# Moving two of the query projection tiles from the background mixer generator into the opening projection loop

A Trainium2 kernel in Tile, reviewed for correctness before it was run.

## The reference

~~~python
import math
import jax, jax.numpy as jnp
from jax import lax
import numpy as np
D_MODEL = 1024
BATCH = 1
SEQ = 512
DEPTH = 1
DEC_BATCH = 8
DEC_SEQ = 1
PAST_LEN = 4096
PAGE_SIZE = 128
PLE_DIM = 256
GDN_HEADS = 8
GDN_DK = 64
GDN_DV = 64
GDN_WIDTH = GDN_HEADS * GDN_DV
GDN_QK_DIM = GDN_HEADS * GDN_DK
CONV_WIDTH = 4
CONV_DIM = 2 * GDN_QK_DIM + GDN_WIDTH
GDN_CHUNK = 64
MLA_HEADS = 8
MLA_NOPE = 64
MLA_ROPE = 32
MLA_VDIM = 64
MLA_QK = MLA_NOPE + MLA_ROPE
MLA_WIDTH = MLA_HEADS * MLA_VDIM
Q_LORA = 384
KV_LORA = 256
ROPE_THETA = 10000.0
ATTN_SCALE = MLA_QK ** -0.5
Q_BLOCK = 128
MIX_WIDTH = GDN_WIDTH + MLA_WIDTH
D_FF = -(-8 * D_MODEL // (3 * 256)) * 256
IN_SPLITS = (CONV_DIM, CONV_DIM + GDN_HEADS, CONV_DIM + 2 * GDN_HEADS,
             CONV_DIM + 2 * GDN_HEADS + GDN_WIDTH,
             CONV_DIM + 2 * GDN_HEADS + GDN_WIDTH + Q_LORA)
IN_DIM = IN_SPLITS[-1] + KV_LORA + MLA_ROPE
EPS = 1e-6
kernel_name = 'hybrid_gdn_mla_parallel_heads_step'
def rmsnorm(x, g):
    xf = x.astype(jnp.float32)
    y = xf * lax.rsqrt(jnp.mean(xf * xf, axis=-1, keepdims=True) + EPS)
    return (y * g.astype(jnp.float32)).astype(x.dtype)
def l2norm(x):
    xf = x.astype(jnp.float32)
    return xf * lax.rsqrt(jnp.sum(xf * xf, axis=-1, keepdims=True) + EPS)
def rope_tables(pos):
    half = MLA_ROPE // 2
    inv_freq = ROPE_THETA ** (-jnp.arange(half, dtype=jnp.float32) / half)
    ang = pos.astype(jnp.float32)[:, None] * inv_freq[None, :]
    return jnp.cos(ang), jnp.sin(ang)
def apply_rope(x, cos, sin):
    extra = x.ndim - 3
    c = cos.reshape(cos.shape[:1] + (1,) * extra + cos.shape[1:])
    s = sin.reshape(sin.shape[:1] + (1,) * extra + sin.shape[1:])
    xf = x.astype(jnp.float32)
    half = MLA_ROPE // 2
    x1, x2 = xf[..., :half], xf[..., half:]
    return jnp.concatenate([x1 * c - x2 * s, x1 * s + x2 * c], axis=-1).astype(x.dtype)
def split_in(z):
    return jnp.split(z, list(IN_SPLITS), axis=-1)
def causal_conv(ext, w):
    s = ext.shape[1] - (CONV_WIDTH - 1)
    y = ext[:, 0:s] * w[0]
    for j in range(1, CONV_WIDTH):
        y = y + ext[:, j:j + s] * w[j]
    return jax.nn.silu(y)
def gdn_prep(conv_out, a, b, a_log, dt_bias):
    bsz, s, _ = conv_out.shape
    q = l2norm(conv_out[..., :GDN_QK_DIM].reshape(bsz, s, GDN_HEADS, GDN_DK)) * (GDN_DK ** -0.5)
    k = l2norm(conv_out[..., GDN_QK_DIM:2 * GDN_QK_DIM].reshape(bsz, s, GDN_HEADS, GDN_DK))
    v = conv_out[..., 2 * GDN_QK_DIM:].reshape(bsz, s, GDN_HEADS, GDN_DV).astype(jnp.float32)
    g = -jnp.exp(a_log.astype(jnp.float32)) * jax.nn.softplus(a.astype(jnp.float32) + dt_bias.astype(jnp.float32))
    beta = jax.nn.sigmoid(b.astype(jnp.float32))
    return q, k, v, g, beta
def gdn_chunked(q, k, v, g, beta):
    bsz, s, h, dk = k.shape
    dv = v.shape[-1]
    c = GDN_CHUNK
    n = s // c
    def to_chunks(t):
        return jnp.moveaxis(t.reshape((bsz, n, c, h) + t.shape[3:]), 3, 1)
    q, k, v, g, beta = [to_chunks(t) for t in (q, k, v, g, beta)]
    gc = jnp.cumsum(g, axis=-1)
    tril = jnp.tril(jnp.ones((c, c), bool))
    strict = jnp.tril(jnp.ones((c, c), bool), -1)
    decay = jnp.exp(jnp.where(tril, gc[..., :, None] - gc[..., None, :], -jnp.inf))
    kb = k * beta[..., None]
    vb = v * beta[..., None]
    a_mat = jnp.where(strict, jnp.einsum('bhncd,bhnsd->bhncs', kb, k) * decay, 0.0)
    eye = jnp.eye(c, dtype=jnp.float32)
    t_inv = lax.linalg.triangular_solve(a_mat + eye, jnp.broadcast_to(eye, a_mat.shape), left_side=True, lower=True)
    u = t_inv @ vb
    w = t_inv @ (kb * jnp.exp(gc)[..., None])
    qk = jnp.einsum('bhncd,bhnsd->bhncs', q, k) * decay
    xs = tuple(jnp.moveaxis(t, 2, 0) for t in (q, k, u, w, gc, qk))
    def step(state, inp):
        q_c, k_c, u_c, w_c, g_c, qk_c = inp
        v_new = u_c - jnp.einsum('bhcd,bhde->bhce', w_c, state)
        o = jnp.einsum('bhcd,bhde->bhce', q_c * jnp.exp(g_c)[..., None], state) + jnp.einsum('bhcs,bhse->bhce', qk_c, v_new)
        g_last = g_c[..., -1]
        state = state * jnp.exp(g_last)[..., None, None] + jnp.einsum(
            'bhcd,bhce->bhde', k_c * jnp.exp(g_last[..., None] - g_c)[..., None], v_new)
        return state, o
    s0 = jnp.zeros((bsz, h, dk, dv), jnp.float32)
    s_fin, o = lax.scan(step, s0, xs)
    o = jnp.moveaxis(o, 0, 2).reshape(bsz, h, s, dv).transpose(0, 2, 1, 3)
    return o, s_fin
def gdn_recurrent(q, k, v, g, beta, s0):
    xs = tuple(jnp.moveaxis(t, 1, 0) for t in (q, k, v, g, beta))
    def step(state, inp):
        q_t, k_t, v_t, g_t, b_t = inp
        state = state * jnp.exp(g_t)[..., None, None]
        delta = (v_t - jnp.einsum('bhd,bhde->bhe', k_t, state)) * b_t[..., None]
        state = state + jnp.einsum('bhd,bhe->bhde', k_t, delta)
        return state, jnp.einsum('bhd,bhde->bhe', q_t, state)
    s_fin, o = lax.scan(step, s0.astype(jnp.float32), xs)
    return jnp.moveaxis(o, 0, 1), s_fin
def gdn_output(o, z, g_out):
    bsz, s = o.shape[:2]
    gate = jax.nn.silu(z.astype(jnp.float32).reshape(bsz, s, GDN_HEADS, GDN_DV))
    return (rmsnorm(o, g_out) * gate).reshape(bsz, s, GDN_WIDTH)
def mla_project(qa, kva, cos, sin, g_q_a, w_q_b, g_q_nope, g_q_rope, g_kv_a, g_k_rope):
    bsz, s = qa.shape[:2]
    q = (rmsnorm(qa, g_q_a) @ w_q_b).reshape(bsz, s, MLA_HEADS, MLA_QK)
    q_nope = rmsnorm(q[..., :MLA_NOPE], g_q_nope)
    q_rope = apply_rope(rmsnorm(q[..., MLA_NOPE:], g_q_rope), cos, sin)
    c_kv = rmsnorm(kva[..., :KV_LORA], g_kv_a)
    k_rope = apply_rope(rmsnorm(kva[..., KV_LORA:], g_k_rope), cos, sin)
    return q_nope, q_rope, c_kv, k_rope
def mla_expand(c_kv, w_kv_b, g_k_nope):
    kv = (c_kv @ w_kv_b).reshape(c_kv.shape[:-1] + (MLA_HEADS, MLA_NOPE + MLA_VDIM))
    return rmsnorm(kv[..., :MLA_NOPE], g_k_nope), kv[..., MLA_NOPE:]
def mla_prompt_attention(q_nope, q_rope, k_nope, k_rope, v):
    bsz, s, h, _ = q_nope.shape
    nb = s // Q_BLOCK
    qn = jnp.moveaxis(q_nope.reshape(bsz, nb, Q_BLOCK, h, MLA_NOPE), 1, 0)
    qr = jnp.moveaxis(q_rope.reshape(bsz, nb, Q_BLOCK, h, MLA_ROPE), 1, 0)
    key_pos = jnp.arange(s)
    kn = k_nope.astype(jnp.float32)
    kr = k_rope.astype(jnp.float32)
    vf = v.astype(jnp.float32)
    def block(args):
        qn_b, qr_b, i = args
        sc = (jnp.einsum('bqhd,bkhd->bhqk', qn_b.astype(jnp.float32), kn)
              + jnp.einsum('bqhd,bkd->bhqk', qr_b.astype(jnp.float32), kr)) * ATTN_SCALE
        qpos = i * Q_BLOCK + jnp.arange(Q_BLOCK)
        sc = jnp.where(qpos[:, None] >= key_pos[None, :], sc, -jnp.inf)
        p = jax.nn.softmax(sc, axis=-1)
        return jnp.einsum('bhqk,bkhd->bqhd', p, vf)
    o = lax.map(block, (qn, qr, jnp.arange(nb)))
    return jnp.moveaxis(o, 0, 1).reshape(bsz, s, h * MLA_VDIM)
def mla_sample_attention(q_nope, q_rope, ckv_new, kr_new, ckv_pool, kr_pool, page_table, w_kv_b, g_k_nope):
    bsz, t, h, _ = q_nope.shape
    qn = q_nope.astype(jnp.float32)
    qr = q_rope.astype(jnp.float32)
    def scores(k_nope, k_rope):
        return (jnp.einsum('bqhd,bkhd->bhqk', qn, k_nope.astype(jnp.float32))
                + jnp.einsum('bqhd,bkd->bhqk', qr, k_rope.astype(jnp.float32))) * ATTN_SCALE
    kn, vv = mla_expand(ckv_new, w_kv_b, g_k_nope)
    causal = jnp.tril(jnp.ones((t, t), bool))
    sc = jnp.where(causal, scores(kn, kr_new), -jnp.inf)
    m = sc.max(axis=-1)
    p = jnp.exp(sc - m[..., None])
    l = p.sum(axis=-1)
    acc = jnp.einsum('bhqk,bkhd->bhqd', p, vv.astype(jnp.float32))
    def page_step(carry, pages):
        m, l, acc = carry
        kn_p, v_p = mla_expand(ckv_pool[pages], w_kv_b, g_k_nope)
        sc_p = scores(kn_p, kr_pool[pages])
        m_new = jnp.maximum(m, sc_p.max(axis=-1))
        alpha = jnp.exp(m - m_new)
        p_p = jnp.exp(sc_p - m_new[..., None])
        l = l * alpha + p_p.sum(axis=-1)
        acc = acc * alpha[..., None] + jnp.einsum('bhqk,bkhd->bhqd', p_p, v_p.astype(jnp.float32))
        return (m_new, l, acc), None
    (m, l, acc), _ = lax.scan(page_step, (m, l, acc), page_table.T)
    o = acc / l[..., None]
    return o.transpose(0, 2, 1, 3).reshape(bsz, t, h * MLA_VDIM)
def layer_tail(h, o_mix, p, w_o, g_ffn, w_ffn_gate, w_ffn_up, w_ffn_down, g_ple, w_ple_gate, w_ple_proj):
    h = h + o_mix.astype(h.dtype) @ w_o
    u = rmsnorm(h, g_ffn)
    h = h + (jax.nn.silu(u @ w_ffn_gate) * (u @ w_ffn_up)) @ w_ffn_down
    gate = jax.nn.sigmoid(rmsnorm(h, g_ple) @ w_ple_gate)
    return h + (p.astype(h.dtype) @ w_ple_proj) * gate
def setup_inputs(seed: int = 0) -> dict:
    key = jax.random.key(seed)
    k = jax.random.split(key, 32)
    def nrm(i, shape, scale):
        return jax.random.normal(k[i], shape, jnp.float32) * scale
    def gain(i, n):
        return 1.0 + 0.02 * jax.random.normal(k[i], (DEPTH, n), jnp.float32)
    n_pages = PAST_LEN // PAGE_SIZE
    n_used = DEC_BATCH * n_pages
    n_phys = n_used + (n_used + 3) // 4
    page_table = jax.random.permutation(k[6], n_phys)[:n_used].reshape(DEC_BATCH, n_pages).astype(jnp.int32)
    a_log = jnp.log(jax.random.uniform(k[12], (DEPTH, GDN_HEADS), jnp.float32, 1.0, 16.0))
    dt = jnp.exp(jax.random.uniform(k[13], (DEPTH, GDN_HEADS), jnp.float32, math.log(1e-3), math.log(1e-1)))
    dt_bias = dt + jnp.log(-jnp.expm1(-dt))
    return {
        'x_prompt': nrm(0, (BATCH, SEQ, D_MODEL), 1.0),
        'x_sample': nrm(1, (DEC_BATCH, DEC_SEQ, D_MODEL), 1.0),
        'cache_ckv': nrm(2, (DEPTH, n_phys, PAGE_SIZE, KV_LORA), 1.0),
        'cache_krope': nrm(3, (DEPTH, n_phys, PAGE_SIZE, MLA_ROPE), 1.0),
        'state_gdn': nrm(4, (DEPTH, DEC_BATCH, GDN_HEADS, GDN_DK, GDN_DV), 0.1),
        'state_conv': nrm(5, (DEPTH, DEC_BATCH, CONV_WIDTH - 1, CONV_DIM), 1.0),
        'page_table': page_table,
        'p_prompt': nrm(7, (DEPTH, BATCH, SEQ, PLE_DIM), 1.0),
        'p_sample': nrm(8, (DEPTH, DEC_BATCH, DEC_SEQ, PLE_DIM), 1.0),
        'g_attn': gain(9, D_MODEL),
        'w_in': nrm(10, (DEPTH, D_MODEL, IN_DIM), D_MODEL ** -0.5),
        'w_conv': nrm(11, (DEPTH, CONV_WIDTH, CONV_DIM), CONV_WIDTH ** -0.5),
        'gdn_a_log': a_log,
        'gdn_dt_bias': dt_bias,
        'g_gdn_out': gain(14, GDN_DV),
        'g_q_a': gain(15, Q_LORA),
        'w_q_b': nrm(16, (DEPTH, Q_LORA, MLA_HEADS * MLA_QK), Q_LORA ** -0.5),
        'g_q_nope': gain(17, MLA_NOPE),
        'g_q_rope': gain(18, MLA_ROPE),
        'g_kv_a': gain(19, KV_LORA),
        'g_k_rope': gain(20, MLA_ROPE),
        'w_kv_b': nrm(21, (DEPTH, KV_LORA, MLA_HEADS * (MLA_NOPE + MLA_VDIM)), KV_LORA ** -0.5),
        'g_k_nope': gain(22, MLA_NOPE),
        'w_o': nrm(23, (DEPTH, MIX_WIDTH, D_MODEL), MIX_WIDTH ** -0.5),
        'g_ffn': gain(24, D_MODEL),
        'w_ffn_gate': nrm(25, (DEPTH, D_MODEL, D_FF), D_MODEL ** -0.5),
        'w_ffn_up': nrm(26, (DEPTH, D_MODEL, D_FF), D_MODEL ** -0.5),
        'w_ffn_down': nrm(27, (DEPTH, D_FF, D_MODEL), D_FF ** -0.5),
        'g_ple': gain(28, D_MODEL),
        'w_ple_gate': nrm(29, (DEPTH, D_MODEL, D_MODEL), D_MODEL ** -0.5),
        'w_ple_proj': nrm(30, (DEPTH, PLE_DIM, D_MODEL), PLE_DIM ** -0.5),
    }
def reference(x_prompt, x_sample, cache_ckv, cache_krope, state_gdn, state_conv, page_table,
              p_prompt, p_sample, g_attn, w_in, w_conv, gdn_a_log, gdn_dt_bias, g_gdn_out,
              g_q_a, w_q_b, g_q_nope, g_q_rope, g_kv_a, g_k_rope, w_kv_b, g_k_nope, w_o,
              g_ffn, w_ffn_gate, w_ffn_up, w_ffn_down, g_ple, w_ple_gate, w_ple_proj):
    bp, seq, _ = x_prompt.shape
    bs, dec_seq, _ = x_sample.shape
    past = page_table.shape[1] * cache_ckv.shape[2]
    cos_p, sin_p = rope_tables(jnp.arange(seq))
    cos_s, sin_s = rope_tables(past + jnp.arange(dec_seq))
    hp, hs = x_prompt, x_sample
    ckv_p_l, kr_p_l, gdn_p_l, conv_p_l = [], [], [], []
    ckv_s_l, kr_s_l, gdn_s_l, conv_s_l = [], [], [], []
    for i in range(DEPTH):
        conv_in, a, b, z, qa, kva = split_in(rmsnorm(hp, g_attn[i]) @ w_in[i])
        ext = jnp.concatenate([jnp.zeros((bp, CONV_WIDTH - 1, CONV_DIM), conv_in.dtype), conv_in], axis=1)
        q, k, v, g, beta = gdn_prep(causal_conv(ext, w_conv[i]), a, b, gdn_a_log[i], gdn_dt_bias[i])
        o_g, s_fin = gdn_chunked(q, k, v, g, beta)
        o_gdn = gdn_output(o_g, z, g_gdn_out[i])
        q_nope, q_rope, ckv, kr = mla_project(qa, kva, cos_p, sin_p, g_q_a[i], w_q_b[i], g_q_nope[i],
                                              g_q_rope[i], g_kv_a[i], g_k_rope[i])
        k_nope, v_mla = mla_expand(ckv, w_kv_b[i], g_k_nope[i])
        o_mla = mla_prompt_attention(q_nope, q_rope, k_nope, kr, v_mla)
        hp = layer_tail(hp, jnp.concatenate([o_gdn, o_mla.astype(o_gdn.dtype)], axis=-1), p_prompt[i], w_o[i],
                        g_ffn[i], w_ffn_gate[i], w_ffn_up[i], w_ffn_down[i], g_ple[i], w_ple_gate[i], w_ple_proj[i])
        ckv_p_l.append(ckv)
        kr_p_l.append(kr)
        gdn_p_l.append(s_fin)
        conv_p_l.append(ext[:, -(CONV_WIDTH - 1):])
        conv_in, a, b, z, qa, kva = split_in(rmsnorm(hs, g_attn[i]) @ w_in[i])
        ext = jnp.concatenate([state_conv[i].astype(conv_in.dtype), conv_in], axis=1)
        q, k, v, g, beta = gdn_prep(causal_conv(ext, w_conv[i]), a, b, gdn_a_log[i], gdn_dt_bias[i])
        o_g, s_fin = gdn_recurrent(q, k, v, g, beta, state_gdn[i])
        o_gdn = gdn_output(o_g, z, g_gdn_out[i])
        q_nope, q_rope, ckv, kr = mla_project(qa, kva, cos_s, sin_s, g_q_a[i], w_q_b[i], g_q_nope[i],
                                              g_q_rope[i], g_kv_a[i], g_k_rope[i])
        o_mla = mla_sample_attention(q_nope, q_rope, ckv, kr, cache_ckv[i], cache_krope[i], page_table,
                                     w_kv_b[i], g_k_nope[i])
        hs = layer_tail(hs, jnp.concatenate([o_gdn, o_mla.astype(o_gdn.dtype)], axis=-1), p_sample[i], w_o[i],
                        g_ffn[i], w_ffn_gate[i], w_ffn_up[i], w_ffn_down[i], g_ple[i], w_ple_gate[i], w_ple_proj[i])
        ckv_s_l.append(ckv)
        kr_s_l.append(kr)
        gdn_s_l.append(s_fin)
        conv_s_l.append(ext[:, -(CONV_WIDTH - 1):])
    y_prompt = hp
    y_sample = hs
    ckv_prompt = jnp.stack(ckv_p_l)
    krope_prompt = jnp.stack(kr_p_l)
    gdn_state_prompt = jnp.stack(gdn_p_l)
    conv_state_prompt = jnp.stack(conv_p_l)
    ckv_sample = jnp.stack(ckv_s_l)
    krope_sample = jnp.stack(kr_s_l)
    gdn_state_sample = jnp.stack(gdn_s_l)
    conv_state_sample = jnp.stack(conv_s_l)
    return (y_prompt, y_sample, ckv_prompt, krope_prompt, gdn_state_prompt, conv_state_prompt,
            ckv_sample, krope_sample, gdn_state_sample, conv_state_sample)
_drawn_inputs = setup_inputs
def setup_inputs(seed=0):
    import zlib
    import numpy as np
    out = dict(_drawn_inputs(seed))
    spreads = {}
    factors = {'cache_ckv': 3.263,
     'cache_krope': 6.209,
     'g_gdn_out': 21.708,
     'g_q_a': 8.0,
     'g_q_nope': 8.0,
     'g_q_rope': 8.0,
     'g_kv_a': 2.898,
     'g_k_rope': 7.413,
     'g_k_nope': 8.0,
     'g_ffn': 4.299,
     'g_ple': 200.0}
    for name, (base, spread) in spreads.items():
        noise = np.random.default_rng([zlib.crc32(name.encode()), seed]).standard_normal(out[name].shape)
        drawn = base * np.exp(spread * noise) if base else spread * noise
        out[name] = __import__('jax').numpy.asarray(drawn.astype(out[name].dtype))
    for name, factor in factors.items():
        out[name] = (out[name] * factor).astype(out[name].dtype)
    return out
~~~

## The kernel before

This version passed the check below.

Parts that the change does not touch are left out, as marked.

~~~python
import numpy as np
from contextlib import ExitStack
import concourse.bass as bass
import concourse.tile as tile
from concourse import mybir
F32 = mybir.dt.float32
F32R = mybir.dt.float32r
I32 = mybir.dt.int32
AF = mybir.ActivationFunctionType
ALU = mybir.AluOpType
AX = mybir.AxisListType
PSUM = bass.MemoryType.PSUM
DRAM = bass.MemoryType.DRAM
P = 128
TC = dict(schedule_with_timeline_sim=True)
D = 1024
SEQ = 512
NB = 8
NT = SEQ + NB
HN = NT // 2
H = 8
DFF = 2816
CONV = 1536
EPS = 1e-6
SCALE = 96 ** -0.5
NEG = -1.0e30
NTL = 33
C_ID, C_MI, C_MS, C_CM = 0, 128, 192, 256
C_COS, C_SIN, C_TRI, C_BLK = 384, 464, 544, 672
C_SEL, C_Z, C_PM, C_MB, C_BO, C_BD, C_PAD, C_S2 = 800, 808, 936, 937, 945, 1073, 1077, 1078
C_W = C_S2 + 512
# ... lines 32 to 59 left out
def kern(tc, I, O, dbg=None, stop=99):
# ... lines 61 to 63 left out
    def pool(name, bufs=1, space=None, side=None):
# ... lines 65 to 69 left out
        return tc.tile_pool(**kw)
# ... lines 71 to 94 left out
    def load_w(wp, src, k, n, name, bufs_raw=3, tag="w", bufs=2):
        raw = wp.tile([P, k, n], F32, tag=tag + "raw", name=name + "_r", bufs=bufs_raw)
        nc.sync.dma_start(raw, src.rearrange("(k p) n -> p k n", p=P))
        return split_w(wp, raw, k, n, name, tag, bufs)
    def split_w(wp, raw, k, n, name, tag="w", bufs=2):
        hi = wp.tile([P, k, n], F32R, tag=tag + "hi", name=name + "_h", bufs=bufs)
        lo = wp.tile([P, k, n], F32R, tag=tag + "lo", name=name + "_l", bufs=bufs)
# ... lines 102 to 111 left out
    def mm2(name):
        return ps_mm.tile([P, 2, 512], F32, tag="mm", name=name)
    def psc(name):
        return ps_c.tile([P, 512], F32, tag="psc", name=name)
    def pss(name):
        return ps_s.tile([P, 512], F32, tag="pss", name=name)
    def psf(q, name):
        return ps_f[q].tile([P, 512], F32, tag=f"psf{q}", name=name)
# ... lines 120 to 123 left out
    kq = stp.tile([P, 2, 4, NT], F32, name="kq")
    oTm = stp.tile([P, 4, NT], F32, name="oTm")
# ... lines 126 to 128 left out
    k_nat = midp.tile([P, 4, 512], F32, name="k_nat")
    v_nat = midp.tile([P, 4, 512], F32, name="v_nat")
    ss_k = midp.tile([P, 4, 8], F32, name="ss_k")
    ss_q = midp.tile([P, 4, 8], F32, name="ss_q")
    ctail = midp.tile([P, 12, 11], F32, name="ctail")
    ysm = midp.tile([P, 12, 8], F32, name="ysm")
    px = ExitStack()
    xp = px.enter_context(pool("xp", side="right"))
    xh = xp.tile([P, 8, NT], F32R, name="xh")
    xl = xp.tile([P, 8, NT], F32R, name="xl")
    rb = xp.tile([P, NT], F32, name="rb")
    rin = xp.tile([P, 5], F32, name="rin")
    wkh = dcp.tile([P, 2, 2, 264], F32R, name="wkh")
    wkl = dcp.tile([P, 2, 2, 264], F32R, name="wkl")
    qah = dcp.tile([P, 2, 2, 8, 4], F32R, name="qah")
    qal = dcp.tile([P, 2, 2, 8, 4], F32R, name="qal")
    bd = dcp.tile([P, 8, 4, 8], F32, name="bd")
    s_new = dcp.tile([P, 8], F32, name="s_new")
    cnew = dcp.tile([NB, 256], F32, name="cnew")
    ab = dcp.tile([P, 5, 16], F32, name="ab")
    idx = dcp.tile([P, 64], I32, name="idx")
    xT_d = dram.tile([P, 8, NT], F32, name="xT_d")
    zs_d = dram.tile([P, 4, NT], F32, name="zs_d")
    q_d = dram.tile([P, 4, 8, 96], F32, name="q_d")
    k_d = dram.tile([P, 4, 8, 96], F32, name="k_d")
    v_d = dram.tile([P, 4, 8, 2, 64], F32, name="v_d")
# ... lines 155 to 157 left out
    natB = m0.tile([P, 5, 304], F32, name="natB")
    natA = m0.tile([P, 5, 384], F32, name="natA")
# ... lines 160 to 164 left out
    warm = keep.tile([P, 1], F32, name="warm")
    gp.memset(warm, 0.0)
    sc.activation(warm, warm, AF.Copy)
    cst = keep.tile([P, C_S2], F32, name="cst")
# ... lines 169 to 171 left out
    def load_x(t):
        xn.append(xq.tile([P, D], F32, tag="xn", name=f"xn{t}", bufs=5))
        src = I["x_prompt"][0, t * P:(t + 1) * P, :] if t < 4 else I["x_sample"].rearrange("b o d -> (b o) d")
        nc.sync.dma_start(xn[t] if t < 4 else xn[t][:NB], src)
    R_GF, R_GP, R_GQ, R_GO, R_WC = 0, 8, 16, 19, 20
    NR = R_WC + 48
    rows = nj.tile([NR, P], F32, name="rows")
    ga8 = nj.tile([8, P], F32, name="ga8")
    ga = keep.tile([P, 8], F32, name="ga")
# ... lines 181 to 187 left out
    for lab, n_ in (("B", 304), ("A", 384)):
        wAB[lab] = (nw.tile([P, 8, n_], F32R, name=f"w{lab}_h"), nw.tile([P, 8, n_], F32R, name=f"w{lab}_l"))
    def load_nat(lab, q):
        hi, lo = wAB[lab]
        n_ = hi.shape[-1]
        raw = nx.tile([P, 4, n_], F32, tag="wraw", name=f"w{lab}{q}_r", bufs=2)
# ... lines 194 to 215 left out
    cols = keep.tile([P, NR], F32, name="cols")
# ... lines 217 to 223 left out
    V_Q, V_KN, V_KR, V_KV, V_AL, V_DT = 0, 96, 160, 192, 448, 456
    vecs = keep.tile([P, 464], F32, name="vecs")
# ... lines 226 to 230 left out
    st = m0.tile([P, 3, 5], F32, name="st")
    st0 = m0.tile([P, 3, 5], F32, name="st0")
    st1 = m0.tile([P, 3, 5], F32, name="st1")
    rst = m0.tile([P, 3, 5], F32, name="rst")
    ve.memset(st, 1.0)
    ssx = m0.tile([P, 5], F32, name="ssx")
    r0 = m0.tile([P, 5], F32, name="r0")
    r1 = m0.tile([P, 5], F32, name="r1")
    ve.memset(ssx, 1.0)
    for t in range(5):
# ... lines 241 to 246 left out
        xg = nx.tile([P, 8, P], F32, tag="xg", name=f"xg{t}", bufs=1)[:, :, :m]
# ... lines 248 to 250 left out
        xr = nx.tile([P, 8, P], F32, tag="junk", name=f"xr{t}", bufs=2)[:, :, :m]
        ve.tensor_copy(xr, p3)
        nc.sync.dma_start(xT_d[:, :, ts_], xr)
    for lab in ("B", "A"):
        for t in range(5) if lab == "A" else ():
            m = P if t < 4 else NB
            junk = nj.tile([P, D], F32, tag="junk2", name=f"junk{t}", bufs=1)
# ... lines 258 to 261 left out
        for t in range(5):
# ... lines 263 to 270 left out
            for q, c0, c1 in parts:
                junk = nj.tile([P, 384], F32, tag="jk", name=f"jk{lab}{t}{q}", bufs=1)
                sc.activation(junk[:m, :c1 - c0], nat[:m, t, c0:c1], AF.Square, accum_out=st[:m, q, t:t + 1])
    prb = mm2("ps_rb")
    for t in range(5):
        n = P if t < 4 else NB
        dg = m0.tile([P, P], F32, tag="dg", name=f"dg{t}", bufs=1)
# ... lines 278 to 284 left out
    ptT = m0.tile([4, 64], I32, name="ptT")
    ptf = m0.tile([4, 64], F32, name="ptf")
# ... lines 287 to 292 left out
    wkT = mb.tile([P, 4, 256], F32, name="wkT")
    qs = mb.tile([NB, 8, 96], F32, name="qs")
    ks = mb.tile([NB, 8, 96], F32, name="ks")
    krn = mb.tile([P, 5, 32], F32, name="krn")
    def to_T(mp, src, K, name, g=None):
        hi = mp.tile([P, K, NT], F32R, name=name + "h")
        lo = mp.tile([P, K, NT], F32R, name=name + "l")
# ... lines 300 to 321 left out
    def rope(mp, dst, src, t0, n, h, name, m=P):
        cc, ss = (cst[:m, c + 16 * t0:c + 16 * (t0 + n)].rearrange("p (t c) -> p t c", t=n).unsqueeze(2)
                  .to_broadcast([m, n, h, 16]) for c in (C_COS, C_SIN))
        ta, tb, td = (mp.tile([P, 4 * h, 16], F32, tag=f"rope{q}", name=f"{name}{q}", bufs=1)[:m, :n * h]
# ... lines 326 to 339 left out
    def latent_heads():
# ... lines 341 to 362 left out
        wkc = mk.tile([P, 2, 512], F32, name="wkc")
        wv = mk.tile([P, 2, 512], F32, name="wv")
# ... lines 365 to 370 left out
        wvh, wvl = split_w(mk, wv, 2, 512, "wv", tag="wvs", bufs=1)
        cT = yield from to_T(mk, natB[:, :, 0:256], 2, "cT")
        for j2 in range(2):
            pq = psf(j2, f"ps_wkT{j2}")
# ... lines 375 to 380 left out
        rq = [mb.tile([P, 5, 8], F32, name=f"rq{q}") for q in range(4)]
# ... lines 382 to 384 left out
        for t in range(5):
# ... lines 386 to 395 left out
            kn = mk.tile([P, 8, 96], F32, tag="kn", name=f"kn{t}", bufs=4) if t < 4 else ks
            k3 = ps[:m].rearrange("p (h c) -> p h c", h=8)
            sq = mk.tile([P, 8, 64], F32, tag="sqk", name=f"sqk{t}", bufs=1)
# ... lines 399 to 401 left out
            if t < 4:
# ... lines 403 to 408 left out
                vs = mk.tile([P, 8, 2, 64], F32R, tag="vs", name=f"vs{t}", bufs=1)
# ... lines 410 to 426 left out
        def samples_q():
            st_ = [mq.tile([NB, 768], F32, tag="sq_", name=f"sq_{q}", bufs=1) for q in range(4)]
# ... lines 429 to 437 left out
            qgT = mq.tile([P, 4, 8], F32, name="qgT")
            ve.tensor_copy(qgT, pq[:, :32].rearrange("p (j b) -> p j b", j=4))
            yield
            qabs = mq.tile([P, 2, 2, 8, 4], F32, name="qabs")
# ... lines 442 to 461 left out
            qrT = mq.tile([P, 8, 8], F32, name="qrT")
# ... lines 463 to 471 left out
        for t in range(5):
            m = P if t < 4 else NB
            ve.tensor_scalar(out=natA[:m, t, :], in0=natA[:m, t, :], scalar1=rst[:m, 2, t:t + 1], scalar2=None,
                             op0=ALU.mult)
        qT = yield from to_T(mq, natA, 3, "qaT", R_GQ)
        for hf in range(2):
            w = load_w(mq, I["w_q_b"][0][:, hf * 384:(hf + 1) * 384], 3, 384, f"wqb{hf}", bufs_raw=1, tag="wq", bufs=1)
            qn = mq.tile([P, 4, 4, 96], F32, tag="qn", name=f"qn{hf}", bufs=2)
            qsh = qs[:, hf * 4:(hf + 1) * 4]
            for t in range(5):
# ... lines 482 to 489 left out
                sq = mq.tile([P, 4, 96], F32, tag="sqq", name=f"sqq{hf}{t}", bufs=1)
# ... lines 491 to 498 left out
            for t in (4, 0, 1, 2, 3):
# ... lines 500 to 506 left out
                if t == 4:
                    rope(mq, qsh[:, :, 64:96].unsqueeze(1), qsh[:, :, 64:96].unsqueeze(1), 4, 1, 4, f"rqs{hf}", NB)
                    if hf:
                        yield from samples_q()
            rope(mq, qn[:, :, :, 64:96], qn[:, :, :, 64:96], 0, 4, 4, f"rq{hf}")
            nc.sync.dma_start(q_d[:, :, hf * 4:(hf + 1) * 4, :], qn)
# ... lines 513 to 515 left out
    NRAW, NKR = 11, 11
    ckv_rows = I["cache_ckv"].rearrange("o n (r t) c -> (o n r) (t c)", t=4)
    kr_rows = I["cache_krope"].rearrange("o n (r t) c -> (o n r) (t c)", t=4)
    raws, krs, dpool = {}, {}, []
    released = [0]
    early = 2
    kr_early = dcp.tile([P, early, P], F32, name="kr_early")
    def gathers():
        n = early if not dpool else min(NB * 8, NRAW + max(early, released[0]))
        while len(raws) < n:
            G = len(raws)
            if G < early:
                raws[G] = oTm.rearrange("p j t -> p (j t)")[:, G * 1024:(G + 1) * 1024].rearrange("p (t c) -> p t c", t=4)
                krs[G] = kr_early[:, G, :]
            else:
                raws[G] = dpool[1].tile([P, 4, 256], F32, tag="raw", name=f"raw{G}", bufs=NRAW)
                krs[G] = dpool[1].tile([P, P], F32, tag="kr", name=f"kr{G}", bufs=NKR)
            off = bass.IndirectOffsetOnAxis(ap=idx[:, G:G + 1], axis=0)
            with tc.high_priority(1500):
                gp.indirect_dma_start(out=raws[G].rearrange("p t c -> p (t c)"), out_offset=None, in_=ckv_rows,
                                      in_offset=off)
                gp.indirect_dma_start(out=krs[G], out_offset=None, in_=kr_rows, in_offset=off)
    def after_heads():
        pm0.close()
        for q in range(2):
            dpool.append(pd_.enter_context(pool(f"d{q}")))
        dpool.append(pd_.enter_context(pool("d2", 2)))
        gathers()
    wk = px.enter_context(pool("wk", 2, side="right"))
    cv = px.enter_context(pool("cv", 2, side="right"))
    def load_win(i):
        c0 = i * P if i < 12 else CONV + 16 + (i - 12) * P
        return [load_w(wk, w_in[q * 512:(q + 1) * 512, c0:c0 + P], 4, P, f"win{i}{q}", bufs_raw=2, bufs=3) for q in range(2)]
    def project_qkv(tiles):
        conv = iter(())
        for i in tiles:
            w = load_win(i)
            ct = cv.tile([P, NT], F32, tag="ct", name=f"ct{i}")
            for hf in range(2):
                ps = psf(hf, f"ps_in{i}{hf}")
                for q in range(2):
                    for k in range(4):
                        for a, b in ((0, 0), (0, 1), (1, 0)):
                            te.matmul(ps[:, :HN], w[q][a][:, k, :], (xh, xl)[b][:, q * 4 + k, hf * HN:(hf + 1) * HN],
                                      start=q + k + a + b == 0, stop=q + k == 4 and a == 1)
                    if q:
                        sl = slice(hf * HN, (hf + 1) * HN)
                        ve.tensor_tensor(out=ct[:, sl], in0=ps[:, :HN], in1=rb[:, sl], op=ALU.mult)
                    next(conv, None)
                    yield
            for _ in conv:
                pass
            conv = convolve(i, ct, psf(0, f"ps_n{i}"))
        for _ in conv:
            yield
    def convolve(i, ct, pn):
        sc.activation(ctail[:, i, :], ct[:, NT - 11:NT], AF.Copy)
        y = cv.tile([P, SEQ], F32, tag="y", name=f"y{i}")
        sc.activation(y, ct[:, :SEQ], AF.Copy, scale=wtap(i, 3))
        for j in (2, 1, 0):
            s = 3 - j
            ve.scalar_tensor_tensor(out=y[:, s:], in0=ct[:, :SEQ - s], scalar=wtap(i, j), in1=y[:, s:],
                                    op0=ALU.mult, op1=ALU.add)
            if j == 1:
                yield
        th = cv.tile([P, NT], F32, tag="th", name=f"th{i}")[:, :SEQ]
        sc.activation(th, y, AF.Tanh)
        yield
        dst = kq[:, 1 - i // 4, i % 4, :SEQ] if i < 8 else y
        ve.scalar_tensor_tensor(out=dst, in0=th, scalar=1.0, in1=y, op0=ALU.add, op1=ALU.mult)
        for t in range(4):
            te.transpose(pn[:, t * P:(t + 1) * P], dst[:, t * P:(t + 1) * P], ident)
        pn4 = pn.rearrange("p (t c) -> p t c", t=4)
        j = i % 4
        if i >= 4:
            sc.activation((k_nat if i < 8 else v_nat)[:, :, j * P:(j + 1) * P], pn4, AF.Copy)
        if i < 8:
            sq = cv.tile([P, NT], F32, tag="th", name=f"sqn{i}")[:, :SEQ]
            sc.activation(sq, pn, AF.Square)
            yield
            ve.tensor_reduce(out=(ss_k if i >= 4 else ss_q)[:, :, 2 * j:2 * j + 2],
                             in_=sq.rearrange("p (t h c) -> p t h c", t=4, h=2), axis=AX.X, op=ALU.add)
        yield
    gathers()
    side = latent_heads()
    conv = iter(())
    for i in (4, 12, 5, 13, 6, 14, 7, 15):
        w = load_win(i)
        ps = mm2(f"ps_in{i}")
        for k in range(8):
            for a, b in ((0, 0), (0, 1), (1, 0)):
                for hf in range(2):
                    te.matmul(ps[:, hf, :HN], w[k // 4][a][:, k % 4, :], (xh, xl)[b][:, k, hf * HN:(hf + 1) * HN],
                              start=k == 0 and a + b == 0, stop=k == 7 and a == 1)
            next(side, None)
            next(conv, None)
        ct = cv.tile([P, NT], F32, tag="ct", name=f"ct{i}")
        ve.tensor_tensor(out=ct.rearrange("p (a n) -> p a n", a=2), in0=ps[:, :, :HN], in1=rb2, op=ALU.mult)
        if i < 12:
            conv = convolve(i, ct, psc(f"ps_n{i}"))
            continue
        th = cv.tile([P, NT], F32, tag="th", name=f"thz{i}")
        sc.activation(th, ct, AF.Tanh, scale=0.5)
        ve.scalar_tensor_tensor(out=th, in0=th, scalar=1.0, in1=ct, op0=ALU.add, op1=ALU.mult)
        nc.sync.dma_start(zs_d[:, i - 12, :], th)
    for _ in side:
        pass
    after_heads()
    d0 = dpool[0]
    pw = d0.tile([P, NTL, 32], F32, name="pw")
    ls = d0.tile([P, 4, 32], F32, name="ls")
    olT = d0.tile([P, 2, 8, NB], F32, name="olT")
    gp.memset(pw, 0.0)
    gp.memset(ls, 0.0)
    def prompt_heads():
        mh = mhp[0]
        for h in range(8):
            vv = mh.tile([P, 4, P], F32R, tag="vv", name=f"vv{h}")
            nc.sync.dma_start(f(vv), v_d[:, :, h].rearrange("p t a c -> p t (a c)"))
            parts = []
            for src, lab in ((q_d, "q"), (k_d, "k")):
                nat = mh.tile([P, 4, 96], F32, tag=lab + "n", name=f"{lab}n{h}", bufs=1)
                nc.sync.dma_start(nat, src[:, :, h, :])
                pk = psf(0, f"ps_{lab}T{h}")
                for t in range(4):
                    te.transpose(pk[:96, t * P:(t + 1) * P], nat[:, t, :], ident)
                hi = mh.tile([96, SEQ], F32R, tag=lab + "h", name=f"{lab}Th{h}", bufs=1)
                lo = mh.tile([96, SEQ], F32R, tag=lab + "l", name=f"{lab}Tl{h}", bufs=1)
                sc.activation(hi, pk[:96, :], AF.Copy)
                ve.tensor_tensor(out=lo, in0=pk[:96, :], in1=f(hi), op=ALU.subtract)
                parts.append((hi, lo))
                yield
            Q, K = parts
            off = (0, 512, 896, 1152)
            pth = mh.tile([P, 1280], F32R, tag="pth", name=f"pth{h}", bufs=1)
            ptl = mh.tile([P, 1280], F32R, tag="ptl", name=f"ptl{h}", bufs=1)
            for i in range(4):
                n_ = (i + 1) * P
                qs = slice(i * P, n_)
                s_ = psf(0, f"ps_sc{h}{i}")[:, :n_]
                te.matmul(s_, Q[0][:, qs], K[0][:, :n_], start=True, stop=False)
                te.matmul(s_, Q[0][:, qs], K[1][:, :n_], start=False, stop=False)
                te.matmul(s_, Q[1][:, qs], K[0][:, :n_], start=False, stop=True)
                ve.tensor_tensor(out=s_[:, qs], in0=s_[:, qs], in1=cst[:, C_CM:C_CM + P], op=ALU.add)
                mx = mh.tile([P, 3], F32, tag="mx", name=f"mx{h}{i}", bufs=4)
                ve.tensor_reduce(out=mx[:, 0:1], in_=s_, axis=AX.X, op=ALU.max)
                ve.tensor_scalar(out=mx[:, 0:1], in0=mx[:, 0:1], scalar1=-SCALE, scalar2=None, op0=ALU.mult)
                pe_ = mh.tile([P, SEQ], F32, tag="pe", name=f"pe{h}{i}")
                sc.activation(pe_[:, :n_], s_, AF.Exp, bias=mx[:, 0:1], scale=SCALE, accum_out=mx[:, 1:2])
                yield
                ve.reciprocal(mx[:, 2:3], mx[:, 1:2])
                sc.activation(pe_[:, :n_], pe_[:, :n_], AF.Copy, scale=mx[:, 2:3])
                pt = psf(0, f"ps_pT{h}{i}")
                for j in range(i + 1):
                    te.transpose(pt[:, j * P:(j + 1) * P], pe_[:, j * P:(j + 1) * P], ident)
                for j in range(i + 1):
                    o = slice(off[j] + (i - j) * P, off[j] + (i - j + 1) * P)
                    sc.activation(pth[:, o], pt[:, j * P:(j + 1) * P], AF.Copy)
                    ve.tensor_tensor(out=ptl[:, o], in0=pt[:, j * P:(j + 1) * P], in1=f(pth)[:, o], op=ALU.subtract)
                yield
            acc = psf(0, f"ps_o{h}")
            for j in range(4):
                w_ = SEQ - j * P
                for n2, b in enumerate((pth, ptl)):
                    te.matmul(acc[:, j * P:], vv[:, j, :], b[:, off[j]:off[j] + w_], start=j == 0 and n2 == 0,
                              stop=j == 3 and n2 == 1)
            e = (h % 2) * 64
            o_ = oTm[e:e + 64, h // 2, 0:SEQ]
            sc.activation(o_, acc[64:128, :], AF.Copy)
            ve.tensor_tensor(out=o_, in0=acc[0:64, :], in1=o_, op=ALU.add)
            yield
        if stop == 2:
            debug("oTm", oTm[:, :, 0:512])
    fac_d = dram.tile([48, SEQ], F32, name="fac_d")
    A_d = dram.tile([2, 64, 32, 32], F32, name="A_d")
    T_d = dram.tile([2, 64, 32, 32], F32, name="T_d")
    X_d = dram.tile([64, 32, 32], F32, name="X_d")
    ys_d = dram.tile([NB, 8, 3, 64], F32, name="ys_d")
    gb_d = dram.tile([NB, 8, 2], F32, name="gb_d")
    os_d = dram.tile([NB, 512], F32, name="os_d")
    rn_d = dram.tile([8, NT], F32, name="rn_d")
    def delta_rule():
        pg = ExitStack()
        g0 = pg.enter_context(pool("g0", side="right"))
        qkT = g0.tile([P, 4, 8, 64], F32, name="qkT")
        u12 = g0.tile([P, 4, 8, 32], F32, name="u12")
        egl = g0.tile([P, 4, 8], F32, name="egl")
        c2 = g0.tile([8, 512], F32, name="c2")
# ... lines 704 to 706 left out
        hist = gc_.tile([P, 12, 24], F32, name="hist")
        for q in range(3):
            scn = gc_.tile([24, 512], F32, tag="scn", name=f"scn{q}")
# ... lines 710 to 716 left out
        yh = gc_.tile([P, 12, 8], F32, tag="yh", name="yh")
        yt = gc_.tile([P, 12, 8], F32, tag="yt", name="yt")
# ... lines 719 to 725 left out
        for q in range(3):
# ... lines 727 to 729 left out
            ctn = gc_.tile([11, 512], F32, tag="scn", name=f"ctn{q}")
# ... lines 731 to 739 left out
        def g5(name):
            return g1.tile([P, 5, 8], F32, name=name)
# ... lines 742 to 756 left out
        ea = g1.tile([P, 8], F32, name="ea")
# ... lines 758 to 763 left out
        gcl = g1.tile([P, 2, 4, 8], F32, name="gcl")
# ... lines 765 to 771 left out
        rkq, n0, n1 = (g1.tile([P, 2, 4, 8], F32, name=n) for n in ("rkq", "rkq0", "rkq1"))
        sskq = g1.tile([P, 2, 4, 8], F32, name="sskq")
# ... lines 774 to 777 left out
        fac = g1.tile([P, 4, 6, 8], F32, name="fac")
        eg = g1.tile([P, 4, 8], F32, name="eg")
        kd = g1.tile([P, 4, 8], F32, name="kd")
# ... lines 781 to 795 left out
        facT = g1.tile([48, SEQ], F32, tag="ysn", name="facT")
# ... lines 797 to 813 left out
        for t in range(4):
            db = g2.tile([P, 3, 8, 64], F32, tag="db", name=f"db{t}")
# ... lines 816 to 819 left out
            dd = g2.tile([P, 8, 64], F32, tag="dd", name=f"dd{t}")
# ... lines 821 to 824 left out
            ea_ = g2.tile([P, 8, 64], F32, tag="ea_", name=f"ea{t}")
            eq_ = g2.tile([P, 8, 64], F32, tag="eq_", name=f"eq{t}")
# ... lines 827 to 831 left out
            at = g2.tile([P, 8, 64], F32, tag="at", name=f"at{t}")
# ... lines 833 to 852 left out
        for j in range(4):
            bk = g2.tile([P, 3, 8, 64], F32, tag="db", name=f"bk{j}").rearrange("p a h c -> p a (h c)")[:, 0:2]
# ... lines 855 to 860 left out
        ysn = g1.tile([NB, 3, 8, 64], F32, name="ysn_s")
        sj = [g2.tile([P, 8, 64], F32, tag=q, name="sj" + q)[:NB] for q in ("dd", "ea_")]
        sn, sn0, sn1, srn = (g1.tile([NB, 2, 8], F32, name=n) for n in ("sn", "sn0", "sn1", "srn"))
# ... lines 864 to 878 left out
        gbn = g1.tile([NB, 8, 2], F32, name="gbn")
# ... lines 880 to 882 left out
        sqk = g0.tile([P, 2, 64], F32, name="sqk")
        sv = g0.tile([P, 32], F32, name="sv")
        sgb = g0.tile([P, 2], F32, name="sgb")
# ... lines 886 to 895 left out
        St = g3.tile([P, 64, 32], F32, name="St")
# ... lines 897 to 902 left out
        big = g3.tile([P, 64, 32], F32, name="big")
        sk = g3.tile([P, 32], F32, name="sk")
# ... lines 905 to 926 left out
        osn = g3.tile([NB, 512], F32, name="osn")
# ... lines 928 to 936 left out
        at_p = gi.tile([P, 32, 32], F32, name="at_p")
        tt_p = gi.tile([P, 32, 32], F32, name="tt_p")
# ... lines 939 to 942 left out
        for j in range(31):
            m, w_ = j + 1, 31 - j
            tmp = gi.tile([P, 256], F32, tag="tmp", name=f"inv{j}", bufs=1)
# ... lines 946 to 951 left out
        tt_x = gi.tile([64, 32, 32], F32, name="tt_x")
# ... lines 953 to 961 left out
        tts = gs.tile([P, 4, 8, 64], F32, name="tts")
        xt = gb.tile([P, 4, 8, 32], F32, name="xt")
        yT = gb.tile([P, 4, 8, 32], F32, name="yT")
# ... lines 965 to 1000 left out
        S = gr.tile([P, 4, P], F32, name="S")
        gp.memset(S, 0.0)
        for n in range(8):
# ... lines 1004 to 1006 left out
            if n:
# ... lines 1008 to 1010 left out
                r_ = gr.tile([P, 512], F32, tag="r", name=f"r{n}")
# ... lines 1012 to 1019 left out
            vn = gr.tile([P, 512], F32, tag="vn", name=f"vn{n}")
# ... lines 1021 to 1055 left out
        for j in range(4):
            sq = g4.tile([P, NT], F32, tag="sqo", name=f"sqo{j}")
# ... lines 1058 to 1062 left out
        no, no0, no1, rno = (g4.tile([P, 5, 8], F32, name=n) for n in ("no", "no0", "no1", "rno"))
# ... lines 1064 to 1067 left out
        rnT = g4.tile([8, NT], F32, name="rnT")
# ... lines 1069 to 1076 left out
        go_ = g4.tile([P, 1], F32, name="go_")
        ve.tensor_scalar(out=go_, in0=cols[:, R_GO:R_GO + 1], scalar1=0.5, scalar2=None, op0=ALU.mult)
        for j in range(4):
            yield
            rbo = g4.tile([P, NT], F32, tag="rbo", name=f"rbo{j}")
# ... lines 1082 to 1084 left out
            zs = g4.tile([P, NT], F32, tag="zs", name=f"zs{j}")
# ... lines 1086 to 1107 left out
    def split_mixers():
        ew = pew.enter_context(pool("ew", 2, side="right"))
        eo = po_.enter_context(pool("eo", side="right"))
        wv = eo.tile([P, 2, 512], F32, name="wv2")
# ... lines 1112 to 1115 left out
        ah = eo.tile([P, 8, NT], F32R, name="ah")
        al = eo.tile([P, 8, NT], F32R, name="al")
# ... lines 1118 to 1123 left out
    def project_delta():
        ew, ah, al = (tail_t[q] for q in ("ew", "ah", "al"))
        eo = tail_t["eo"]
        for i in range(8):
# ... lines 1128 to 1134 left out
            xr = eo.tile([P, NT], F32, tag="xr", name=f"xres{i}", bufs=2)
# ... lines 1136 to 1139 left out
    d2 = dpool[2]
    dr = pd_.enter_context(pool("dr", 2))
    def rotary(b, srp):
        for g0_, n_ in ((0, 3), (3, 3), (6, 2)):
            pr_ = pss(f"ps_kr{b}{g0_}")
            for g in range(n_):
                te.transpose(pr_[:, g * P:(g + 1) * P], krs[b * 8 + g0_ + g], ident)
            krT = dr.tile([P, 3 * P], F32, tag="krT", name=f"krT{b}{g0_}", bufs=1)
            sc.activation(krT[:, :n_ * P], pr_[:, :n_ * P], AF.Copy)
            yield
            for g in range(n_):
                te.matmul(pr_[:, 384 + g * 32:416 + g * 32], krT[:, g * P:(g + 1) * P],
                          bd[:, b].rearrange("p j h -> p (j h)"), start=True, stop=True)
            ve.tensor_copy(srp[:, g0_ * 4:(g0_ + n_) * 4, :],
                           pr_[:, 384:384 + n_ * 32].rearrange("p (j h) -> p j h", h=8))
            yield
    def key_norms(b, q, S_, ssq):
        t8 = slice(q * 8, q * 8 + 8)
        rs, r0, r1 = (dr.tile([P, 8, 8], F32, tag=f"rs{a}", name=f"rs{b}{q}{a}") for a in range(3))
        rsqrt(rs, ssq[:, t8], 1.0 / 64, r0, r1, ve if q == 3 else gp)
        (ve if q == 3 else gp).tensor_tensor(out=S_[:, t8], in0=S_[:, t8], in1=rs, op=ALU.mult)
    def softmax_pv(b, S_, srp):
        ve.tensor_tensor(out=S_[:, 0:32], in0=S_[:, 0:32], in1=srp, op=ALU.add)
        ve.tensor_scalar(out=S_[:, 32, :], in0=s_new, scalar1=cst[:, C_MB + b:C_MB + b + 1], scalar2=None, op0=ALU.add)
        m8 = dr.tile([P, 8], F32, tag="m8", name=f"m8{b}")
        ve.tensor_reduce(out=m8, in_=S_.rearrange("p t h -> p h t"), axis=AX.X, op=ALU.max)
        yield
        pm = pss(f"ps_m{b}")
        te.transpose(pm[:8, :P], m8, ident)
        mx = dr.tile([8, 1], F32, tag="mx8", name=f"mx{b}")
        ve.tensor_reduce(out=mx, in_=pm[:8, :P], axis=AX.X, op=ALU.max)
        d8 = dr.tile([8, 8], F32, tag="d8", name=f"d8{b}")
        ve.tensor_scalar(out=d8, in0=ident[:8, :8], scalar1=mx, scalar2=None, op0=ALU.mult)
        yield
        te.matmul(pm[:, P:P + 8], ones[:8, :], d8, start=True, stop=True)
        ve.tensor_tensor(out=S_, in0=S_, in1=pm[:, P:P + 8].unsqueeze(1).to_broadcast([P, NTL, 8]), op=ALU.subtract)
        yield
        sc.activation(pw[:, :, 0:8], S_, AF.Exp, scale=SCALE)
        ve.tensor_reduce(out=ls[:, 0, 0:8], in_=pw[:, :, 0:8].rearrange("p t h -> p h t"), axis=AX.X, op=ALU.add)
        ve.tensor_copy(ls[:, 1:4, 0:8], ls[:, 0:1, 0:8].to_broadcast([P, 3, 8]))
        yield
        acc = pss(f"ps_pv{b}")
        for i in range(NTL):
            c = i % 4
            o = acc[32 * c:32 * c + 32, 0:256]
            if i < 32:
                te.matmul(o, pw[:, i, :], raws[b * 8 + i // 4][:, i % 4, :], start=i < 4, stop=0 < i - 28 < 4,
                          tile_position=(0, 32 * c))
            else:
                te.matmul(o, pw[:8, 32, :], cnew, start=False, stop=True, tile_position=(0, 0))
            if i % 8 == 7:
                released[0] = b * 8 + i // 4 + 1
                yield
        asb = dr.tile([P, 256], F32, tag="asb", name=f"asb{b}", bufs=1)
        sc.activation(asb, acc[:, 0:256], AF.Copy)
        yield
        po = pss(f"ps_l{b}")
        te.matmul(po[:, 0:1], ls.rearrange("p a h -> p (a h)"), ones[:, 0:1], start=True, stop=True)
        rl = dr.tile([P, 1], F32, tag="rl", name=f"rl{b}")
        ve.tensor_tensor(out=rl, in0=po[:, 0:1], in1=cst[:, C_PAD:C_PAD + 1], op=ALU.add)
        ve.reciprocal(rl, rl)
        sl = dr.tile([P, 8], F32, tag="sl", name=f"sl{b}")
        ve.tensor_scalar(out=sl, in0=cst[:, C_SEL:C_SEL + 8], scalar1=rl, scalar2=None, op0=ALU.mult)
        yield
        for k in range(2):
            te.matmul(po[:, 8 + k * 8:16 + k * 8], asb[:, k * P:(k + 1) * P], sl, start=True, stop=True)
        ve.tensor_copy(olT[:, :, :, b], po[:, 8:24].rearrange("p (k h) -> p k h", k=2))
        yield
    def latents_T(n):
        raw = raws[n // 2]
        pt = psc(f"ps_cT{n}")
        for s in range(2):
            for k in range(2):
                te.transpose(pt[:, (s * 2 + k) * P:(s * 2 + k + 1) * P],
                             raw[:, (n % 2) * 2 + s, k * P:(k + 1) * P], ident)
        hi = d2.tile([P, 4, P], F32R, tag="cth", name=f"cth{n}")
        lo = d2.tile([P, 4, P], F32R, tag="ctl", name=f"ctl{n}")
        p4 = pt.rearrange("p (a c) -> p a c", a=4)
        sc.activation(hi, p4, AF.Copy)
        ve.tensor_tensor(out=lo, in0=p4, in1=f(hi), op=ALU.subtract)
        return hi, lo
    pmh = ExitStack()
    mhp = []
    def mixers():
        yield from project_qkv((0, 1, 2, 3, 8, 9, 10, 11))
        px.close()
        mhp.append(pmh.enter_context(pool("mh", 2, side="right")))
        two = [[delta_rule(), 0.6, 0.0], [prompt_heads(), 0.4, 0.0]]
        while two:
            for g in list(two):
                g[2] += g[1]
                while g[2] >= 1.0:
                    g[2] -= 1.0
                    if next(g[0], two) is two:
                        two.remove(g)
                        break
            yield
        pmh.close()
        mid.close()
        yield from split_mixers()
    filler = mixers() if stop != 4 else iter(())
    soft = iter(())
    pace = 0.0
    cur = None
    for n in range(NB * 16):
        b, i0 = n // 16, (n % 16) * 2
        if i0 == 0:
            c0 = 0 if b % 2 == 0 else 4
            q0 = 0 if b % 2 == 0 else 260
            qo = 0 if b % 2 == 0 else 256
            wo = 4 if b % 2 == 0 else 0
            ve.tensor_copy(wkh[:, :, :, q0:q0 + 4], f(qah)[:, :, :, b, :])
            ve.tensor_copy(wkl[:, :, :, q0:q0 + 4], f(qal)[:, :, :, b, :])
            ssq = d2.tile([P, 32, 8], F32, tag="ssq", name=f"ssq{b}")
            S_ = d2.tile([P, NTL, 8], F32, tag="S_", name=f"S{b}")
            srp = d2.tile([P, 32, 8], F32, tag="srp", name=f"srp{b}")
        gathers()
        if cur is None:
            cur = latents_T(0)
        nxt = latents_T(n + 1) if n + 1 < NB * 16 else None
        if i0 == 0:
            rot = rotary(b, srp)
        for s in range(2):
            i = i0 + s
            pk = mm2(f"ps_K{b}{i}")
            for k in range(2):
                for x, y in ((cur[0], wkh), (cur[0], wkl), (cur[1], wkh)):
                    for hf in range(2):
                        te.matmul(pk[:, hf, :260], x[:, s * 2 + k, :], y[:, k, hf, c0:c0 + 260],
                                  start=k == 0 and x is cur[0] and y is wkh, stop=k == 1 and x is cur[1])
            sq = d2.tile([P, 2, 256], F32, tag="sqk", name=f"sqk{b}{i}")
            sc.activation(sq, pk[:, :, wo:wo + 256], AF.Square)
            sc.activation(S_[:, i, :].rearrange("p (f h) -> p f h", f=2), pk[:, :, qo:qo + 4], AF.Copy)
            ve.tensor_reduce(out=ssq[:, i, :], in_=sq.rearrange("p f (h c) -> p (f h) c", h=4), axis=AX.X, op=ALU.add)
            if i % 8 == 7:
                key_norms(b, i // 8, S_, ssq)
            if i >= 24:
                next(rot, None)
            else:
                next(soft, None)
            pace += 1.1
            while pace >= 1.0:
                next(filler, None)
                pace -= 1.0
        cur = nxt
        if i0 == 30:
            for _ in soft:
                pass
            for _ in rot:
                pass
            soft = softmax_pv(b, S_, srp)
    for _ in filler:
        pass
    for _ in project_delta():
        next(soft, None)
        next(soft, None)
    for _ in soft:
        pass
    ew, ah, al, wv = (tail_t[q] for q in ("ew", "ah", "al", "wv"))
    pov = pss("ps_ov")
    for h in range(8):
        j, e = h // 2, h % 2
        for k in range(2):
            te.matmul(pov[e * 64:(e + 1) * 64, j * 8:(j + 1) * 8], wv[:, k, h * 64:(h + 1) * 64], olT[:, k, h, :],
                      start=k == 0, stop=k == 1)
    ovs = d0.tile([P, 4, NB], F32, name="ovs")
    ve.tensor_copy(ovs, pov[:, :32].rearrange("p (j b) -> p j b", j=4))
    ve.tensor_copy(ah[:, 4:8, SEQ:NT], ovs)
    ve.tensor_tensor(out=al[:, 4:8, SEQ:NT], in0=ovs, in1=f(ah)[:, 4:8, SEQ:NT], op=ALU.subtract)
# ... lines 1309 to 1314 left out
    uh = e0.tile([P, 8, NT], F32R, name="uh")
    ul = e0.tile([P, 8, NT], F32R, name="ul")
    rr, sa = kq[:, 0, 0, :], kq[:, 0, 1, :]
    ex = pt_s.enter_context(pool("ex", 2))
    def norm_input(i, g, hi, lo, first):
        sq = ex.tile([P, NT], F32, tag="sq", name=f"sq{g}{i}")
# ... lines 1321 to 1329 left out
    def norm_scale(name):
        ps = psc("ps_" + name)
        n5, n0, n1 = (ex.tile([P, 5], F32, tag=f"n5{q}", name=f"{name}{q}") for q in range(3))
# ... lines 1333 to 1368 left out
    fh = ef.tile([P, 22, NT], F32R, name="fh")
    fl = ef.tile([P, 22, NT], F32R, name="fl")
    for i in range(22):
# ... lines 1372 to 1376 left out
        gt = ex.tile([P, NT], F32, tag="gt", name=f"gt{i}")
        th = ex.tile([P, NT], F32, tag="th", name=f"tf{i}")
# ... lines 1379 to 1402 left out
    pe2 = el.tile([P, 5, 256], F32, name="pe2")
    nc.sync.dma_start(pe2[:, 0:4, :], I["p_prompt"][0, 0].rearrange("(t p) c -> p t c", p=P))
    nc.sync.dma_start(pe2[:NB, 4, :], I["p_sample"][0, :, 0, :])
    eh = el.tile([P, 2, NT], F32R, name="eh")
    eL = el.tile([P, 2, NT], F32R, name="eL")
# ... lines 1408 to 1417 left out
    for i in range(8):
# ... lines 1419 to 1431 left out
        gt = ex.tile([P, NT], F32, tag="gt", name=f"ggt{i}")
        th = ex.tile([P, NT], F32, tag="th", name=f"gth{i}")
        yo = el.tile([P, 4, P], F32, tag="yo", name=f"yo{i}", bufs=2)
# ... lines 1435 to 1450 left out
        yq = el.tile([NB, P], F32, tag="yq", name=f"yq{i}", bufs=2)
# ... lines 1452 to 1458 left out
_INS = ['x_prompt', 'x_sample', 'cache_ckv', 'cache_krope', 'state_gdn', 'state_conv', 'page_table', 'p_prompt',
# ... lines 1460 to 1462 left out
_OUTS = [('y_prompt', (1, 512, 1024)), ('y_sample', (8, 1, 1024)), ('ckv_prompt', (1, 1, 512, 256)),
# ... lines 1464 to 1466 left out
def kernel(**inputs):
    import concourse.bacc as _bacc
    from concourse.bass_utils import run_bass_kernel_spmd as _run
    nc = _bacc.Bacc("TRN2", target_bir_lowering=False, num_devices=1)
    arrays, ins, outs = {}, {}, {}
    for name in _INS:
        a = np.ascontiguousarray(inputs[name])
        arrays[f"in_{name}_dram"] = a
        ins[name] = nc.dram_tensor(f"in_{name}_dram", a.shape, mybir.dt.from_np(a.dtype), kind="ExternalInput").ap()
    a = constants()
    arrays["in_cst_dram"] = a
    ins["cst"] = nc.dram_tensor("in_cst_dram", a.shape, F32, kind="ExternalInput").ap()
    for i, (name, shape) in enumerate(_OUTS):
        outs[name] = nc.dram_tensor(f"out_{i}_dram", shape, F32, kind="ExternalOutput").ap()
# ... lines 1481 to 1485 left out
~~~

## The change

The change rebalances the input projection. Query tiles 0 and 1 leave `project_qkv`, which fills gaps in the paged sample attention, and join the opening loop that already projects the key and gate tiles beside `latent_heads`. The background generator then has six tiles instead of eight and reaches the delta rule and prompt attention sooner. The arithmetic and the destinations of the query tiles stay the same.

~~~diff
--- before.py
+++ after.py
@@ -598,9 +598,9 @@
         yield
     gathers()
     side = latent_heads()
     conv = iter(())
-    for i in (4, 12, 5, 13, 6, 14, 7, 15):
+    for i in (4,12,5,13,6,14,7,15,0,1):
         w = load_win(i)
         ps = mm2(f"ps_in{i}")
         for k in range(8):
             for a, b in ((0, 0), (0, 1), (1, 0)):
@@ -1220,9 +1220,9 @@
         return hi, lo
     pmh = ExitStack()
     mhp = []
     def mixers():
-        yield from project_qkv((0, 1, 2, 3, 8, 9, 10, 11))
+        yield from project_qkv((2,3,8,9,10,11))
         px.close()
         mhp.append(pmh.enter_context(pool("mh", 2, side="right")))
         two = [[delta_rule(), 0.6, 0.0], [prompt_heads(), 0.4, 0.0]]
         while two:
~~~

## The check

The check is the build for the chip, then a run in the instruction-level simulator with its race detector on. The run must end, and the outputs must be finite and agree with the reference within bounds. The ways it can end:

A. it passes
B. a data race: two accesses to the same memory (SBUF, PSUM or DRAM) that nothing orders, a PSUM bank conflict among them
C. a semaphore race: a wait that different increments can meet, or an increment or clear that is not ordered with a wait and can change what the wait sees
D. deadlock or hang: instructions wait on each other for ever, whether the build finds the cycle, the simulator stops, or the run times out
E. NaN or inf turns up in an output or on the way
F. wrong values: finite, but they differ from the reference by more than the check allows
G. a read of memory that was never written or still holds another tile's data, or an access out of bounds
H. the build refuses the kernel: no space, an operand or instruction that the hardware rules do not allow, or a check of the builder such as low-precision accumulation
I. the chip stops the program with an error

## The review, before the run

**Least trusted place: who runs the last `convolve` generator of the opening loop.** `convolve` is a generator, so calling it emits no instruction. The loop ends a convolution tile with `conv = convolve(i, ct, psc(f"ps_n{i}"))` and `continue`. The generator advances only through `next(conv, None)` in the eight `k` trips of the following tile.

In the old order each convolution tile was followed by a gate tile, and the last entry was 15, which takes the `i < 12` false path. Tile 7 was therefore drained during tile 15. For `i < 8` the generator has four yields, all in its main path, so eight calls are enough.

The new order ends `7, 15, 0, 1`:
- Tile 15 drains `convolve(7)`.
- Tile 0 finds the generator exhausted, then binds `convolve(0)`.
- Tile 1's eight trips drain `convolve(0)`, then the loop binds `convolve(1)` and ends.

The next lines are `for _ in side: pass` and `after_heads()`. No `for _ in conv` follows. `project_qkv` does have such a drain, but its `conv` is a local that starts as `iter(())`. Its new list `(2,3,8,9,10,11)` does not contain 1. `convolve(1)` never runs at all.

**What is left unwritten.** Three regions have `convolve(1)` as their only visible writer:
- `ctail[:, 1, :]`, normally from `sc.activation(ctail[:, i, :], ct[:, NT - 11:NT], AF.Copy)`.
- `kq[:, 1, 1, :SEQ]`, query channels 128 to 255, which are heads 2 and 3.
- `ss_q[:, :, 2:4]`, their sums of squares.

These tiles get slots from their other writes, so the build has no obvious reason to object. They come from `stp` and `midp`, which are laid out at the start. No earlier pool is seen to close beneath them, so their bytes should be never-written NaN rather than an older tile's data.

`delta_rule` is the evident consumer. It builds the convolution history, the sample convolution and the convolution-state outputs (`hist`, `yh`, `ctn`), the norms (`sskq`), and the chunk products over `kq`. Its bodies are partly left out. The convolution state, the delta rule's outputs and then `y_prompt` and `y_sample` depend on the missing data. Tile's tracking cannot help, because there is no write to order the read against.

**Earlier start of `prompt_heads` against the early gathers.** `raws[0]` and `raws[1]` live in `oTm`, and `prompt_heads` overwrites it.
- The first batch's PV reads both on the fifth `next(soft)` of batch 1, iteration 37. By then the filler has advanced about floor(36 × 1.1) = 39 times.
- `project_qkv` now yields 6 × 4 + 3 = 27 times instead of 35.
- Head 0 writes `oTm` on its eleventh advance. At 0.4 per turn that is 28 turns, so about filler step 55 (formerly 63). The read still comes first in program order, and Tile orders the pair.

**Checked and found safe.**
- Tile 0 is complete. Its four yields fit in tile 1's eight trips, and it writes `kq[:, 1, 0]`, `ctail[:, 0]` and `ss_q[:, :, 0:2]`.
- Tile coverage: the two lists together still project every tile 0 to 15 exactly once. Projection is complete; only the convolution of tile 1 is missing.
- `load_win(0)` and `load_win(1)` use the same shapes and tags, with `bufs_raw=2, bufs=3`. No SBUF is added.
- PSUM: projections use `mm2`. `convolve(0)` uses `psc`, written after tile 7's last use. `ps_n1` is never written, so it should take no slot.
- `xh`, `xl`, `rb` and `cv` stay open until `px.close()` inside `mixers`.
- `next(side, None)` tolerates exhaustion, and the drain after the loop remains.
- Semaphores are generated by Tile; no explicit count changes.

**E against G.** The cause is a missing write. The simulator should see it as NaN, since never-written memory is filled with NaN and no earlier tile owned these bytes. G remains possible if the read itself is reported.

Chances: A 2%, B 1%, C 0.5%, D 1.5%, E 61%, F 2%, G 30%, H 1.5%, I 0.5%.

Forecast: E.

## The result

The version read memory that it had not written, or went out of bounds.

~~~text
RuntimeError: Attempt to read data for sbuf tensor ctail_90 (id: 12) accessed memory that's partially uninitialized
~~~

## Why

**The fault.** `convolve` is a generator, so `conv = convolve(i, ct, psc(f"ps_n{i}"))` emits no instruction. Its body runs only when something calls `next` on it. In the opening loop that is `next(conv, None)`, called once per `k`, so eight times during the following tile. After the loop only `side` is drained:

`for _ in side:`
`    pass`

The order used to be `(4, 12, 5, 13, 6, 14, 7, 15)`. Each convolution tile was followed by a gate tile, and the last entry, 15, takes the path that binds no generator. For `i < 8` a convolution has four yields, so eight calls finish it. The loop thus needed no drain of `conv`, but only because of the order of its list.

The new list ends `7,15,0,1`:
- Tile 15 finishes `convolve(7)`.
- Tile 0 calls an exhausted generator, then binds `convolve(0)`.
- Tile 1 finishes `convolve(0)`, then binds `convolve(1)`, and the loop ends.

`project_qkv` starts from its own `conv = iter(())`, and its list no longer holds 1. The outer `conv` is not used again in the printed lines, so nothing advances `convolve(1)`.

**From there to the message.** The first instruction of `convolve(1)` would have been `sc.activation(ctail[:, i, :], ct[:, NT - 11:NT], AF.Copy)`. `ctail` is `[P, 12, 11]`, filled one row per convolution tile. Eleven of the twelve rows are written; row 1, 11 floats or 44 bytes per partition, is not. That fits "partially uninitialized" on `ctail_90`.

The same lost generator leaves `kq[:, 1, 1, :SEQ]` and `ss_q[:, :, 2:4]` without their visible writer. The message does not name those tiles.

**The smallest repair, not run.** Drain the generator after the loop, as `project_qkv` does with its own, before `after_heads()`:

`for _ in conv:`
`    pass`

This emits the missing write of `ctail` and the missing `kq` and `ss_q` work, so it cures the cause. The `cv` pool is still open there, since `px.close()` comes later, in `mixers`. An order that ends on a gate tile, such as `7,0,1,15`, would also have each generator finished by the next tile (not run).

A memset of `ctail` would only silence this message. Query heads 2 and 3 would still lack their convolution.

The shorter list in `project_qkv` is consistent with the longer opening loop: together they project each tile once.

**Not settled.** The instruction that made the refused read is not shown; the reads of `ctail` lie in omitted lines, probably in the opening part of `delta_rule`. How many rows of `ctail` that read spans is unknown. No run shows that the drained version passes, or that the earlier start of the mixers is harmless.

## On a chip

It would do harm on a chip: by the code, the convolution of query tile 1 is never issued, so whatever bytes lie in that row of `ctail`, and in the matching parts of `kq` and `ss_q`, would be used as data. Outputs that depend on them would most likely be wrong, and nothing shown would raise an error. This rests on the code; no chip run is shown.

## The review in hindsight

The review found the cause and the first missing write, `ctail[:, 1, :]`, but forecast E instead of G, which it gave 30%. The deciding step was "`convolve` is a generator, so calling it emits no instruction", followed by tracing the new tail of the list and finding "No `for _ in conv` follows".

The letter went wrong at "The simulator should see it as NaN, since never-written memory is filled with NaN and no earlier tile owned these bytes." That assumed the read itself would most likely go through, although the next sentence left G open "if the read itself is reported". The tool refused the read as partially uninitialized. The printed code could not settle which report comes first, because the reading lines are omitted. It did show that eleven of the twelve rows of `ctail` are written, the mixed state that the message describes.

## What to carry to other kernels

When a loop advances a generator made in its previous trip, ask who finishes the one made in the last trip. Changing the order or length of the list can remove a drain that only the old last element provided, so trace the final two trips and look for a drain after the loop. Building a tile from slices written one per trip lets a lost trip leave a hole that the simulator can refuse at the read. Fix the missing producer; filling the hole does not restore the other work that was lost with it.
